# A change to a kernel

A Trainium2 kernel in Tile. Each change is traced through the code before it is run; then its result is given, and at the end why.

## The inputs

From the reference program:

~~~python
D_MODEL = 1024
BATCH = 1
SEQ = 1024
DEPTH = 2
N_MEM = 256
XA_HEADS = 4
XA_HEAD_DIM = D_MODEL // XA_HEADS
GM_CHUNK = 128
GM_INNER = D_MODEL
GM_GROUPS = 8
GM_GROUP_DIM = GM_INNER // GM_GROUPS
RW_HEAD_DIM = 64
RW_HEADS = D_MODEL // RW_HEAD_DIM
RW_DECAY_LORA = max(32, int(round(1.8 * D_MODEL ** 0.5 / 32)) * 32)
RW_AAA_LORA = max(32, int(round(1.8 * D_MODEL ** 0.5 / 32)) * 32)
RW_MV_LORA = max(32, int(round(1.3 * D_MODEL ** 0.5 / 32)) * 32)
RW_GATE_LORA = max(32, int(round(0.6 * D_MODEL ** 0.8 / 32)) * 32)
RW_GN_EPS = 64e-5
NORM_EPS = 1e-12
D_FF = -(-8 * D_MODEL // (3 * 256)) * 256
RMS_EPS = 1e-6
LN_EPS = 1e-5
kernel_name = "gmlp_rwkv7_interleaved_memxattn_sandwich"
_first_inputs = setup_inputs
_narrow_inputs = setup_inputs
~~~

The reference program's inputs, by name, type and shape:

~~~text
x: float32 [1, 1024, 1024]
mem: float32 [1, 256, 1024]
norm_gains: float32 [2, 6, 1024]
mem_norm_gains: float32 [2, 1024]
xa_wq: float32 [2, 1024, 1024]
xa_wkv: float32 [2, 1024, 2048]
xa_wo: float32 [2, 1024, 1024]
ffn_w_in: float32 [2, 1024, 5632]
ffn_w_out: float32 [2, 2816, 1024]
gm_w_in: float32 [1, 1024, 2048]
gm_b_in: float32 [1, 2048]
gm_ln_g: float32 [1, 1024]
gm_ln_b: float32 [1, 1024]
gm_w_s: float32 [1, 8, 128, 128]
gm_b_s: float32 [1, 8, 128]
gm_w_out: float32 [1, 1024, 1024]
rw_mix: float32 [1, 6, 1024]
rw_w_rkv: float32 [1, 3, 1024, 1024]
rw_w0: float32 [1, 1024]
rw_w1: float32 [1, 1024, 64]
rw_w2: float32 [1, 64, 1024]
rw_a0: float32 [1, 1024]
rw_a1: float32 [1, 1024, 64]
rw_a2: float32 [1, 64, 1024]
rw_g1: float32 [1, 1024, 160]
rw_g2: float32 [1, 160, 1024]
rw_k_k: float32 [1, 1024]
rw_k_a: float32 [1, 1024]
rw_r_k: float32 [1, 16, 64]
rw_ln_g: float32 [1, 1024]
rw_ln_b: float32 [1, 1024]
rw_w_o: float32 [1, 1024, 1024]
rw_v0: float32 [0, 1024]
rw_v1: float32 [0, 1024, 32]
rw_v2: float32 [0, 32, 1024]
~~~

## The kernel

This version passes the check below. Parts that the changes do not touch are left out, as marked.

~~~python
from contextlib import ExitStack
import concourse.bass as bass
import concourse.tile as tile
from concourse import mybir
from concourse.masks import make_identity
F32 = mybir.dt.float32
F32R = mybir.dt.float32r
BF16 = mybir.dt.bfloat16
AF = mybir.ActivationFunctionType
ALU = mybir.AluOpType
AX = mybir.AxisListType
PSUM = bass.MemoryType.PSUM
P = 128
S = 1024
D = 1024
KD = D // P
NT = S // P
D_FF = 2816
RMS_EPS = 1e-6
LN_EPS = 1e-5
class Trunk:
    def __init__(self, tc, ctx, I):
        self.tc, self.nc, self.I = tc, tc.nc, I
        nc = self.nc
        ep = ctx.enter_context
        self.const = ep(tc.tile_pool(name="const", bufs=1))
        self.sm = ep(tc.tile_pool(name="sm", bufs=20))
        self.ps = ep(tc.tile_pool(name="ps", bufs=8, space=PSUM))
        self.A = ep(tc.tile_pool(name="A", bufs=32))
        self.ident = self.const.tile([P, P], F32, name="ident")
        make_identity(nc, self.ident)
        self.junk = self.const.tile([P, 512], BF16, name="junk")
# ... lines 33 to 36 left out
    def open_main(self, wr, wp, t4):
        self.main = ExitStack()
        ep = self.main.enter_context
        self.wr = ep(self.tc.tile_pool(name="wr", bufs=wr))
        self.wp = ep(self.tc.tile_pool(name="wp", bufs=wp))
        self.t4 = ep(self.tc.tile_pool(name="t4", bufs=t4))
        self.gb = ep(self.tc.tile_pool(name="gb", bufs=2))
    def close_main(self):
        self.main.close()
    def later(self, task):
        self.tasks.append(task)
    def tick(self, n=1):
        for _ in range(n):
            if self.tasks:
                try:
                    next(self.tasks[0])
                except StopIteration:
                    self.tasks.pop(0)
    def drain(self):
        while self.tasks:
            self.tick()
    def x(self, half):
        while half not in self.xT:
            assert self.tasks
            self.tick()
        return self.xT[half]
    def order(self, n, lead):
        return [(m, 0) for m in range(lead)] + [(m, 1) for m in range(lead)] + [(m, h) for m in range(lead, n) for h in range(2)]
    def a32(self):
        return self.A.tile([P, D], F32, name="a", tag="a")
    def a32r(self):
        return self.A.tile([P, D], F32R, name="a", tag="a")
    def bank(self):
        return self.ps.tile([P, 512], F32, name="ps", tag="ps")
    def small(self, n=1):
        return self.sm.tile([P, n], F32, name="sm", tag="sm")
    def tmp(self):
        return self.t4.tile([P, D], F32, name="t4", tag="t4")
    def dram(self, shape, dtype=F32):
        self.ndram += 1
        return self.tc.dram_tile(shape, dtype, name=f"scr{self.ndram}")
    def split(self, hi, lo, src):
        self.nc.scalar.copy(hi, src)
        self.nc.vector.tensor_sub(lo, src, hi)
    def wsplit(self, dma_pairs):
        nc = self.nc
        raw = self.wr.tile([P, D], F32, name="wr", tag="wr")
        for dst, src in dma_pairs(raw):
            nc.sync.dma_start(dst, src)
        hi = self.wp.tile([P, D], F32R, name="wh", tag="wh")
        lo = self.wp.tile([P, D], F32R, name="wl", tag="wl")
        self.split(hi, lo, raw)
        return hi, lo
    def wcols(self, w, c0):
        def f(raw):
            return [(raw.rearrange("p (k c) -> p k c", k=KD),
                     w[:, c0:c0 + P].rearrange("(k p) c -> p k c", p=P))]
        hi, lo = self.wsplit(f)
        return hi.rearrange("p (k c) -> p k c", k=KD), lo.rearrange("p (k c) -> p k c", k=KD)
    def wrows(self, w, r0, c0=0):
        return self.wsplit(lambda raw: [(raw, w[r0:r0 + P, c0:c0 + D])])
    def mm3(self, out, ah, al, bh, bl, start, stop):
        nc = self.nc
        nc.tensor.matmul(out, lhsT=ah, rhs=bh, start=start, stop=False)
        nc.tensor.matmul(out, lhsT=ah, rhs=bl, start=False, stop=False)
        nc.tensor.matmul(out, lhsT=al, rhs=bh, start=False, stop=stop)
    def wrows2(self, w, r0, c0):
        def f(raw):
            return [(raw.rearrange("p (k c) -> p k c", k=2),
                     w[r0:r0 + 2 * P, c0:c0 + 512].rearrange("(k p) c -> p k c", p=P))]
        hi, lo = self.wsplit(f)
        return hi.rearrange("p (k c) -> p k c", k=2), lo.rearrange("p (k c) -> p k c", k=2)
    def proj_cols(self, w, xT, n=512, rate=1):
        ps = self.bank()
        wh, wl = w
        xh, xl = xT
        for k in range(KD):
            self.mm3(ps[:, :n], wh[:, k, :], wl[:, k, :], xh[k], xl[k], k == 0, k == KD - 1)
            if k % 4 == 3:
                self.tick(rate)
        return ps
    def rows_pass(self, xT, half, w, c0, evac, rate=1):
        xh, xl = xT
        for c in range(2):
            banks = [self.bank() for _ in range(4)]
            for kk in range(KD // 2):
                wh, wl = self.wrows2(w, kk * 2 * P, c0 + c * 512)
                for k2 in range(2):
                    k = 2 * kk + k2
                    for t in range(4):
                        ts_ = slice(t * P, (t + 1) * P)
                        self.mm3(banks[t], xh[k][:, ts_], xl[k][:, ts_], wh[:, k2, :], wl[:, k2, :], k == 0, k == KD - 1)
                    self.tick(rate)
            for t in range(4):
                evac(c, half * 4 + t, banks[t])
    def chunks(self):
        out = []
        for _ in range(2):
            tl = [self.a32r() for _ in range(KD // 2)]
            out.append([tl[k // 2][:, (k % 2) * 512:(k % 2) * 512 + 512] for k in range(KD)])
        return out
    def rstd(self, ss, scale, eps):
        nc = self.nc
        n = ss.shape[1]
        v = self.small(n)
        nc.vector.tensor_scalar(v, ss, scale, eps, op0=ALU.mult, op1=ALU.add)
        s = self.small(n)
        nc.scalar.activation(s, v, AF.Sqrt)
# ... lines 145 to 147 left out
        nc.vector.tensor_mul(t, r, r)
        nc.vector.tensor_mul(t, t, v)
        nc.vector.tensor_scalar(t, t, -0.5, 1.5, op0=ALU.mult, op1=ALU.add)
        o = self.small(n)
        nc.vector.tensor_mul(o, r, t)
        return o
    def gain_bc(self, row):
        g = self.gb.tile([P, D], F32, name="gb", tag="gb")
        self.nc.sync.dma_start(g, row.partition_broadcast(P))
        return g
    def sumsq(self, ss, src):
        for c in range(2):
            self.nc.scalar.activation(self.junk, src[:, c * 512:c * 512 + 512], AF.Square, accum_out=ss[:, c:c + 1])
    def sums(self, n):
        s = self.small(2 * n)
        return s, s.rearrange("p (c n) -> p c n", c=2)
    def rstd2(self, s, n, scale, eps):
        self.nc.vector.tensor_add(s[:, 0:n], s[:, 0:n], s[:, n:2 * n])
        return self.rstd(s[:, 0:n], scale, eps)
    def turn(self, half, xs):
        nc = self.nc
        if self.fp32_in:
            if not self.hF:
                self.hF = [self.a32() for _ in range(KD)]
            out = self.hF
        else:
            out = self.chunks()
        for k in range(KD):
            ps = self.bank()
            for t in (3, 2, 1, 0):
                nc.tensor.transpose(ps[:, t * P:(t + 1) * P], xs[t][:, k * P:(k + 1) * P], self.ident)
            if self.fp32_in:
                nc.scalar.copy(out[k][:, half * 512:half * 512 + 512], ps)
            else:
                self.split(out[0][k], out[1][k], ps)
            yield
        self.xT[half] = out
    def start(self, x, g):
        self.xT = {}
        def task(half):
            nc = self.nc
            xs = []
            s, s3 = self.sums(4)
            for i in range(4):
                t = half * 4 + i
                a = self.a32()
                nc.sync.dma_start(a, x[t * P:(t + 1) * P, :])
                xs.append(a)
            yield
            for i in range(4):
                self.sumsq(s3[:, :, i], xs[i])
            yield
            r = self.rstd2(s, 4, 1.0 / D, RMS_EPS)
            for i in range(4):
                nc.vector.scalar_tensor_tensor(out=xs[i], in0=xs[i], scalar=r[:, i:i + 1], in1=g, op0=ALU.mult, op1=ALU.mult)
            yield
            yield from self.turn(half, xs)
        for half in range(2):
            self.later(task(half))
    def closer(self, gpost_row, xin, xout, gpre_row):
        nc = self.nc
        gpost = self.gain_bc(gpost_row)
        gpre = None if gpre_row is None else self.gain_bc(gpre_row)
        self.xT, self.hF = {}, []
        fp32_in = self.fp32_in
        def close(tiles, hs, s):
            n = len(tiles)
            xr = []
            for t in tiles:
                xr.append(self.tmp())
                nc.sync.dma_start(xr[-1], xin[t * P:(t + 1) * P, :])
            yield
            r = self.rstd2(s, n, 1.0 / D, RMS_EPS)
            yield
            s, s3 = self.sums(n)
            for i, t in enumerate(tiles):
                nc.vector.scalar_tensor_tensor(out=xr[i], in0=hs[i], scalar=r[:, i:i + 1], in1=xr[i], op0=ALU.mult, op1=ALU.add)
                nc.sync.dma_start(xout[t * P:(t + 1) * P, :], xr[i])
                if gpre is not None:
                    self.sumsq(s3[:, :, i], xr[i])
                yield
            if gpre is None:
                return
            r = self.rstd2(s, n, 1.0 / D, RMS_EPS)
            yield
            for i in range(n):
                nc.vector.scalar_tensor_tensor(out=hs[i], in0=xr[i], scalar=r[:, i:i + 1], in1=gpre, op0=ALU.mult, op1=ALU.mult)
            yield
            self.fp32_in = fp32_in
            yield from self.turn(tiles[0] // 4, hs)
        close.gpost, close.follow = gpost, gpre is not None
        return close
    def out_rows(self, xT, w, close, rate=1):
        nc = self.nc
        for half in range(2):
            hs = []
            s, s3 = self.sums(4)
            def evac(c, t, ps):
                i = t % 4
                if c == 0:
                    hs.append(self.a32())
                cs = slice(c * 512, c * 512 + 512)
                nc.scalar.activation(self.junk, ps, AF.Square, accum_out=s3[:, c:c + 1, i])
                nc.vector.tensor_mul(hs[i][:, cs], ps, close.gpost[:, cs])
            self.rows_pass(xT(half), half, w, 0, evac, rate)
            self.later(close(range(half * 4, half * 4 + 4), hs, s))
    def ffn(self, w_in, w_out, mk_close):
        nc = self.nc
        y = None
        sizes = [2] * 9 + [4]
        m0 = 0
        for gi, size in enumerate(sizes):
            first, last = gi == 0, gi == len(sizes) - 1
            group, ws, hf = [], [], []
            for m, half in self.order(size, size if first else 0):
                if half == 0:
                    ws.append((self.wcols(w_in, (m0 + m) * P), self.wcols(w_in, D_FF + (m0 + m) * P)))
                    hf.append(self.tmp())
                    group.append((self.a32r(), self.a32r()))
                sl = slice(half * 512, half * 512 + 512)
                pg = self.proj_cols(ws[m][0], self.x(half))
                pu = self.proj_cols(ws[m][1], self.x(half))
                h = hf[m][:, sl]
                nc.scalar.activation(h, pg, AF.Silu)
                nc.vector.tensor_mul(h, h, pu)
                if first:
                    self.split(group[m][0][:, sl], group[m][1][:, sl], h)
                elif half == 1:
                    self.split(*group[m], hf[m])
            group = [(hh, hl, self.wrows(w_out, (m0 + m) * P)) for m, (hh, hl) in enumerate(group)]
            m0 += size
            if first:
                y = [self.a32() for _ in range(NT)]
            if last:
                close = mk_close()
                n = 4 if close.follow else 1
            for t in range(NT):
                ts_ = slice(t * P, (t + 1) * P)
                if last and t % n == 0:
                    s, s3 = self.sums(n)
                for c in range(2):
                    cs = slice(c * 512, c * 512 + 512)
                    ps = self.bank()
                    for i, (hh, hl, (wh, wl)) in enumerate(group):
                        self.mm3(ps, hh[:, ts_], hl[:, ts_], wh[:, cs], wl[:, cs], i == 0, i == size - 1)
                    if first:
                        nc.vector.tensor_copy(y[t][:, cs], ps)
                    else:
                        nc.vector.tensor_add(y[t][:, cs], ps, y[t][:, cs])
                    if last:
                        nc.scalar.activation(self.junk, y[t][:, cs], AF.Square, accum_out=s3[:, c:c + 1, t % n])
                        nc.vector.tensor_mul(y[t][:, cs], y[t][:, cs], close.gpost[:, cs])
                    self.tick()
                if last and t % n == n - 1:
                    self.later(close(range(t - n + 1, t + 1), y[t - n + 1:t + 1], s))
    def params(self, parts):
        nc = self.nc
        n = sum(a.shape[0] for a in parts)
        rows = self.tmp()
        at = 0
        for a in parts:
            nc.sync.dma_start(rows[at:at + a.shape[0], 0:P], a)
            at += a.shape[0]
        ps = self.bank()
        nc.tensor.transpose(ps[:, :n], rows[:n, 0:P], self.ident[:n, :n])
        out = self.const.tile([P, n], F32, name="pcol")
        nc.vector.tensor_copy(out, ps[:, :n])
        return out
    def gmlp(self, w_in, b_in, ln_b, w_s, b_s, w_out, bu, lng, mk_close):
        nc = self.nc
        ws = self.tmp()
        wsv = ws.rearrange("t (g s) -> t g s", g=KD)
        nc.sync.dma_start(wsv, w_s.rearrange("g t s -> t g s"))
        nc.gpsimd.affine_select(out=wsv, in_=wsv, pattern=[[0, KD], [-1, P]], base=0, channel_multiplier=1,
                                compare_op=ALU.is_ge, fill=0.0)
        wt = self.tmp()
        wth, wtl = self.a32r(), self.a32r()
        for j in range(2):
            ps = self.bank()
            for i in range(4):
                g = 4 * j + i
                nc.tensor.transpose(ps[:, i * P:(i + 1) * P], ws[:, g * P:(g + 1) * P], self.ident)
            js = slice(j * 512, j * 512 + 512)
            nc.vector.tensor_copy(wt[:, js], ps)
            self.split(wth[:, js], wtl[:, js], wt[:, js])
        q = self.a32()
        lb = self.gain_bc(ln_b)
        bs = self.gain_bc(b_s.rearrange("g t -> (g t)"))
        for j in range(2):
            ps = self.bank()
            for i in range(4):
                gs = slice((4 * j + i) * P, (4 * j + i + 1) * P)
                nc.tensor.matmul(ps[:, i * P:(i + 1) * P], lhsT=lb[:, gs], rhs=wt[:, gs], start=True, stop=True)
            js = slice(j * 512, j * 512 + 512)
            nc.vector.tensor_add(q[:, js], ps, bs[:, js])
        bv = self.gain_bc(b_in[D:])
        mixed = [self.a32() for _ in range(KD)]
        def gate(half, vs):
            s = self.small(4)
            for i in range(4):
                nc.scalar.activation(vs[i], vs[i], AF.Gelu, accum_out=s[:, i:i + 1])
                yield
            nm = self.small(4)
            nc.vector.tensor_scalar_mul(nm, s, -1.0 / D)
            ss, ss3 = self.sums(4)
            for i in range(4):
                for c in range(2):
                    nc.scalar.activation(self.junk, vs[i][:, c * 512:c * 512 + 512], AF.Square, bias=nm[:, i:i + 1],
                                         accum_out=ss3[:, c:c + 1, i])
            yield
            r = self.rstd2(ss, 4, 1.0 / D, LN_EPS)
            yield
            for i in range(4):
                nc.vector.tensor_scalar(vs[i], vs[i], nm[:, i:i + 1], r[:, i:i + 1], op0=ALU.add, op1=ALU.mult)
                vh, vl = self.a32r(), self.a32r()
                self.split(vh, vl, vs[i])
                yield
                ts_ = slice((half * 4 + i) * P, (half * 4 + i + 1) * P)
                for j in range(2):
                    pm = self.bank()
                    for g4 in range(4):
                        gs = slice((4 * j + g4) * P, (4 * j + g4 + 1) * P)
                        self.mm3(pm[:, g4 * P:(g4 + 1) * P], vh[:, gs], vl[:, gs], wth[:, gs], wtl[:, gs], True, True)
                    for g4 in range(4):
                        g = 4 * j + g4
                        nc.vector.scalar_tensor_tensor(out=mixed[g][:, ts_], in0=pm[:, g4 * P:(g4 + 1) * P], scalar=lng[:, g:g + 1],
                                                       in1=q[:, g * P:(g + 1) * P], op0=ALU.mult, op1=ALU.add)
                    yield
        for half in range(2):
            vs = []
            def evac(c, t, ps):
                cs = slice(c * 512, c * 512 + 512)
                if c == 0:
                    vs.append(self.tmp())
                nc.vector.tensor_add(vs[t % 4][:, cs], ps, bv[:, cs])
            self.rows_pass(self.x(half), half, w_in, D, evac)
            self.later(gate(half, vs))
        prod = [self.chunks(), self.chunks()]
        ws = []
        for m, half in self.order(KD, 4):
            if half == 0:
                ws.append(self.wcols(w_in, m * P))
            elif m == 0:
                self.drain()
            ps = self.proj_cols(ws[m], self.x(half))
            nc.scalar.activation(ps, ps, AF.Gelu, bias=bu[:, m:m + 1])
            f = mixed[m][:, half * 512:half * 512 + 512]
            nc.vector.tensor_mul(f, f, ps)
            if half == 1:
                for i in range(2):
                    self.split(prod[i][0][m], prod[i][1][m], mixed[m][:, i * 512:i * 512 + 512])
        self.out_rows(lambda half: prod[half], w_out, mk_close())
    def mem_kv(self, mem, g_row, wkv):
        nc = self.nc
        gm = self.a32()
        nc.sync.dma_start(gm, g_row.partition_broadcast(P))
        ms = []
        s, s3 = self.sums(2)
        for t in range(2):
            a = self.a32()
            nc.sync.dma_start(a, mem[t * P:(t + 1) * P, :])
            self.sumsq(s3[:, :, t], a)
            ms.append(a)
        r = self.rstd2(s, 2, 1.0 / D, RMS_EPS)
        for t in range(2):
            nc.vector.scalar_tensor_tensor(out=ms[t], in0=ms[t], scalar=r[:, t:t + 1], in1=gm, op0=ALU.mult, op1=ALU.mult)
        mh = [self.a32r() for _ in range(2)]
        ml = [self.a32r() for _ in range(2)]
        for j in range(4):
            ps = self.bank()
            for i in range(2):
                k = 2 * j + i
                for t in range(2):
                    nc.tensor.transpose(ps[:, i * 256 + t * P:i * 256 + (t + 1) * P], ms[t][:, k * P:(k + 1) * P], self.ident)
            js = slice((j % 2) * 512, (j % 2) * 512 + 512)
            self.split(mh[j // 2][:, js], ml[j // 2][:, js], ps)
        mk = lambda tl, k: tl[k // 4][:, (k % 4) * 256:(k % 4) * 256 + 256]
        kv = self.dram([4, P, 2, 1024])
        for h in range(4):
            kt = self.t4.tile([P, 2, 512], F32R, name="t4", tag="t4")
            for dt in range(2):
                ps = self.proj_cols(self.wcols(wkv, (2 * h + dt) * P), [[mk(x, k) for k in range(KD)] for x in (mh, ml)], 256)
                ds = slice(dt * 256, dt * 256 + 256)
                self.split(kt[:, 0, ds], kt[:, 1, ds], ps[:, :256])
            nc.gpsimd.dma_start(kv[h, :, :, 0:512], kt)
        banks = [[self.bank() for _ in range(2)] for _ in range(2)]
        for k in range(KD):
            wh, wl = self.wrows(wkv, k * P, D)
            for mt in range(2):
                a = slice(mt * P, (mt + 1) * P)
                for c in range(2):
                    cs = slice(c * 512, c * 512 + 512)
                    self.mm3(banks[mt][c], mk(mh, k)[:, a], mk(ml, k)[:, a], wh[:, cs], wl[:, cs], k == 0, k == KD - 1)
            self.tick()
        for mt in range(2):
            vt = [self.t4.tile([P, 4, 256], F32R, name="t4", tag="t4") for _ in range(2)]
            for c in range(2):
                self.split(*[v[:, 2 * c:2 * c + 2, :].rearrange("p h d -> p (h d)") for v in vt], banks[mt][c])
            for i in range(2):
                nc.gpsimd.dma_start(kv[:, :, i, 512 + mt * 256:512 + mt * 256 + 256].rearrange("h p d -> p h d"), vt[i])
        return kv
    def xattn(self, kv, wq, wo, mk_close):
        nc = self.nc
        q, ws = [], []
        for m, half in self.order(KD, 4):
            if half == 0:
                ws.append(self.wcols(wq, m * P))
                q.append(self.a32())
            ps = self.proj_cols(ws[m], self.x(half))
            nc.scalar.copy(q[m][:, half * 512:half * 512 + 512], ps)
        self.drain()
        oc = [[[], []], [[], []]]
        scale = 1.0 / 16.0
        def load(half, h):
            kvh, kvl = self.a32r(), self.a32r()
            nc.gpsimd.dma_start(kvh, kv[h, :, 0])
            nc.gpsimd.dma_start(kvl, kv[h, :, 1])
            qh, ql = self.a32r(), self.a32r()
            for dt in range(2):
                ds = slice(dt * 512, dt * 512 + 512)
                self.split(qh[:, ds], ql[:, ds], q[2 * h + dt][:, half * 512:half * 512 + 512])
            return {"kv": (kvh, kvl), "q": (qh, ql)}
        def scores(T, tp):
            kvh, kvl = T["kv"]
            qh, ql = T["q"]
            if tp == 0:
                T["p"] = self.tmp()
            ps = self.bank()
            for i in range(2):
                for dt in range(2):
                    ts_ = slice(dt * 512 + (tp * 2 + i) * P, dt * 512 + (tp * 2 + i + 1) * P)
                    ms = slice(dt * 256, dt * 256 + 256)
                    self.mm3(ps[:, i * 256:i * 256 + 256], qh[:, ts_], ql[:, ts_], kvh[:, ms], kvl[:, ms], dt == 0, dt == 1)
            mx, nm, sm, rs = [self.small(2) for _ in range(4)]
            nc.vector.tensor_reduce(mx, ps.rearrange("p (i m) -> p i m", i=2), axis=AX.X, op=ALU.max)
# ... lines 483 to 490 left out
        def turn(T, tp):
            if tp == 0:
                T["pt"] = [self.a32r().rearrange("p (m t) -> p m t", m=2) for _ in range(2)]
            p = T["p"][:, tp * 512:tp * 512 + 512]
            pt = self.bank()
            for mc in range(2):
                for i in range(2):
                    nc.tensor.transpose(pt[:, mc * 256 + i * P:mc * 256 + (i + 1) * P],
                                        p[:, i * 256 + mc * P:i * 256 + (mc + 1) * P], self.ident)
            ds = slice(tp * 256, tp * 256 + 256)
            self.split(T["pt"][0][:, :, ds], T["pt"][1][:, :, ds], pt.rearrange("p (m t) -> p m t", m=2))
# ... lines 502 to 531 left out
        for _ in heads(0):
            pass
        self.later(heads(1))
        def xT(half):
            if half == 1:
                self.drain()
            return oc[half]
        self.out_rows(xT, wo, mk_close(), 2)
    def rwkv_consts(self, pool):
        nc = self.nc
        self.mask = pool.tile([P, 2, 1, 64], F32, name="mask")
        nc.gpsimd.memset(self.mask, 1.0)
        for r in (0, 64):
            for c, base in ((0, -1), (1, 0)):
                v = self.mask[r:r + 64, c, 0, :]
                nc.gpsimd.affine_select(out=v, in_=v, pattern=[[1, 64]], base=base, channel_multiplier=-1,
                                        compare_op=ALU.is_ge, fill=0.0)
        self.chunk_on = pool.tile([P, 512], BF16, name="chunk_on")
        nc.gpsimd.memset(self.chunk_on, 1.0)
        nc.gpsimd.memset(self.chunk_on.rearrange("p (c t) -> p c t", t=64)[:, :, 0:1], 0.0)
    def mixed(self, half, i, kk, C):
        nc = self.nc
        lo = half * 512
# ... lines 555 to 565 left out
    def shifted(self, out, half, i, C):
        xh, xl = [], []
        for kk in range(KD // 2):
            for x, y in zip((xh, xl), self.mixed(half, i, kk, C)):
                x += [y[:, :512], y[:, 512:]]
            yield
        out[half] = xh, xl
    def lora_in(self, w, c0, n, reps):
        m = reps * n
        def f(raw):
            v = raw[:, 0:KD * m].rearrange("p (k c) -> p k c", k=KD)
            return [(v[:, :, r * n:r * n + n], w[:, c0:c0 + n].rearrange("(k p) c -> p k c", p=P)) for r in range(reps)]
        nc = self.nc
        raw = self.wr.tile([P, D], F32, name="wr", tag="wr")
        for dst, src in f(raw):
            nc.sync.dma_start(dst, src)
        hi = self.wp.tile([P, D], F32R, name="wh", tag="wh")
        lo = self.wp.tile([P, D], F32R, name="wl", tag="wl")
        self.split(hi[:, :KD * m], lo[:, :KD * m], raw[:, :KD * m])
        return [x[:, :KD * m].rearrange("p (k c) -> p k c", k=KD) for x in (hi, lo)]
    def lora_stack(self, w, r0, n):
        nc = self.nc
        raw = self.wr.tile([P, D], F32, name="wr", tag="wr")
        for r in range(2):
            nc.sync.dma_start(raw[r * n:r * n + n, :], w[r0:r0 + n, :])
        st = self.a32r()
        nc.scalar.copy(st[0:2 * n, :], raw[0:2 * n, :])
        nc.vector.tensor_sub(st[n:2 * n, :], raw[n:2 * n, :], st[n:2 * n, :])
        return st
# ... lines 595 to 608 left out
        for ps, (w, n, reps, func, hi, lo) in zip(banks, parts):
# ... lines 610 to 618 left out
    def rwkv_keys(self, W, C, d, half, x):
# ... lines 620 to 639 left out
        ps = self.bank()
# ... lines 641 to 644 left out
        nc.sync.dma_start(d["rn"][:, sl], rn[0:16, :512])
    def rwkv_cols(self, w, d, half, x, rate=1):
        nc = self.nc
        for m in range(KD):
            rt = self.tmp()[:, :512]
            ps = self.proj_cols(self.wcols(w, m * P), x, rate=rate)
            nc.scalar.copy(rt, ps)
            nc.sync.dma_start(d[m, :, half * 512:half * 512 + 512], rt)
    def rwkv_rows(self, w, d, half, x):
        nc = self.nc
        vs = []
        def evac(c, t, ps):
            if c == 0:
                vs.append(self.tmp())
            v = vs[t % 4]
            nc.scalar.copy(v[:, c * 512:c * 512 + 512], ps)
            if c == 1:
                nc.sync.dma_start(d[t * P:(t + 1) * P, :], v)
        self.rows_pass(x, half, w, 0, evac)
    def rwkv_project(self, W, C, before_last, D_):
# ... lines 665 to 669 left out
        self.sel = self.const.tile([P, 2], F32, name="sel")
# ... lines 671 to 690 left out
        G = {}
        def gate():
            wA = self.lora_in(W["g1"], 0, P, 1)
            wB = self.lora_in(W["g1"], P, 32, 2)
            gt = G["t"] = [self.a32r() for _ in range(4)]
            for half in range(2):
                yield from self.lora_mid(half, 5, C, [(wA, P, 1, AF.Sigmoid, gt[0], gt[1]), (wB, 32, 2, AF.Sigmoid, gt[2], gt[3])])
        xs = [{}, {}, {}]
# ... lines 699 to 702 left out
        for _ in self.shifted(xs[0], 0, 1, C):
            pass
        for u, (j, half) in enumerate(units):
# ... lines 706 to 723 left out
        def gate_out():
            gh, gl, gh2, gl2 = G["t"]
            g2h, g2l = self.wrows(W["g2"], 0)
            st = self.lora_stack(W["g2"], P, 32)
            for m in range(KD):
                ms = slice(m * P, (m + 1) * P)
                o = self.tmp()
                for half in range(2):
                    sl = slice(half * 512, half * 512 + 512)
                    ps = self.bank()
                    self.mm3(ps, g2h[:, ms], g2l[:, ms], gh[:, sl], gl[:, sl], True, False)
                    nc.tensor.matmul(ps, lhsT=st[0:64, ms], rhs=gh2[0:64, sl], start=False, stop=False)
                    nc.tensor.matmul(ps, lhsT=st[0:32, ms], rhs=gl2[0:32, sl], start=False, stop=True)
                    nc.scalar.copy(o[:, sl], ps)
                nc.sync.dma_start(d["g"][m], o)
                self.tick(2)
        return d, gate_out
    def rwkv_prep(self, R, B, pi, p, half, d, C):
        nc = self.nc
        T = B["T"][pi] = {}
        sl = slice(half * 512, half * 512 + 512)
        ck = lambda x: x.rearrange("p (c t) -> p c t", t=64)
        tt = lambda: R["tt"].tile([P, 512], F32, name="tt", tag="tt")
        ld = {}
        for n in ("sig", "k", "rn", "a", "r"):
            x = ld[n] = R["ld"].tile([P, 512], F32, name="ld", tag="ld")
# ... lines 750 to 773 left out
        T["D"] = R["D"].tile([P, 9], F32, name="D", tag="D")
        nc.vector.tensor_mul(T["D"][:, 0:7], ck(ee)[:, 0:7, 63], em[:, 1:8])
        nc.vector.tensor_copy(T["D"][:, 7:8], ck(ee)[:, 7, 63:64])
        nc.vector.tensor_copy(T["D"][:, 8:9], em[:, 0:1])
        AR = T["AR"] = self.A.tile([P, 8, 2, 64], F32, name="ar", tag="a")
        trans = lambda shape: R["bk"].tile(shape, F32, name="bk", tag="bk") if "bk" in R else self.A.tile(shape, F32, name="bk", tag="a")
        BK = trans([P, 8, 2, 64])
# ... lines 781 to 790 left out
        T["bo"] = R["D"].tile([P, 8], F32, name="bo", tag="bo")
        nc.scalar.copy(T["bo"], pb[:, 0:8])
        GA = trans([P, 2, 8, 64])
        T["GR"] = self.A.tile([P, 2, 8, 64], F32, name="gr", tag="a")
        T["BT"] = self.A.tile([P, 8, P], F32, name="bt", tag="a")
# ... lines 796 to 816 left out
        UV = T["UV"] = self.A.tile([P, 8, 2, 64], F32, name="uv", tag="a")
# ... lines 818 to 827 left out
    def rwkv_batch(self):
        return {"T": [None] * 4,
                "D1": self.dram([2, 4, 2, 8, 32, 32]),
                "D2": self.dram([2, 4, 2, 8, 32, 32]),
                "D3": self.dram([4, 2, 8, 32, 32]), "D4": self.dram([4, 2, 8, 32, 32])}
    def rwkv_solve(self, R, B):
        nc = self.nc
        fl = lambda x: x.rearrange("b p h c i t -> (b p h c) (i t)")
        A = R["inv"].tile([P, 32, 32], F32, name="invA", tag="invA")
        nc.sync.dma_start(A.rearrange("p i t -> p (i t)"), fl(B["D1"]))
        Z = R["inv"].tile([P, 32, 32], F32, name="invZ", tag="invZ")
        nc.gpsimd.memset(Z, 0.0)
        nc.gpsimd.memset(Z.rearrange("p i t -> p (i t)")[:, 0:1024:33], 1.0)
        yield
        pend = None
        for i in range(31):
            for t in range(i + 1, min(i + 3, 32)):
                nc.vector.scalar_tensor_tensor(out=Z[:, 0:i + 1, t], in0=Z[:, 0:i + 1, i], scalar=A[:, i, t:t + 1], in1=Z[:, 0:i + 1, t],
                                               op0=ALU.mult, op1=ALU.add)
            if pend:
                nc.vector.tensor_add(pend[0], pend[0], pend[1])
                pend = None
            n = 29 - i
            if n > 0:
                pr = R["inv"].tile([P, 256], F32, name="invP", tag="invP", bufs=3)[:, 0:(i + 1) * n].rearrange("p (j t) -> p j t", j=i + 1)
                nc.gpsimd.tensor_mul(pr, Z[:, 0:i + 1, i:i + 1].broadcast_to([P, i + 1, n]),
                                     A[:, i:i + 1, i + 3:32].broadcast_to([P, i + 1, n]))
                pend = Z[:, 0:i + 1, i + 3:32], pr
            yield
        X = R["inv"].tile([64, 32, 32], F32, name="invX", tag="invA")
        nc.gpsimd.tensor_copy(X, Z[0:64].rearrange("p j t -> p t j"))
        nc.sync.dma_start(fl(B["D2"]), Z.rearrange("p i t -> p (i t)"))
        nc.sync.dma_start(B["D3"].rearrange("p h c i t -> (p h c) (i t)"), X.rearrange("p i t -> p (i t)"))
        yield
    def rwkv_merge(self, R, B):
        nc = self.nc
        for pi, T in enumerate(B["T"]):
            r0 = 64 * (pi % 2)
            if r0 == 0:
                zt = R["z"].tile([P, 2, 8, 64], F32, name="z", tag="z")
# ... lines 868 to 870 left out
            x1 = R["x1"].tile([32, 2, 2, 8, 32], F32, name="x1", tag="x1")
# ... lines 872 to 883 left out
            tt = R["x1"].tile([P, 512], F32, name="x1t", tag="x1t")
# ... lines 885 to 894 left out
    def rwkv_chunks(self, R, B, ps_, half, states):
        nc = self.nc
        Ts = B["T"]
        for pi, p in enumerate(ps_):
            if half == 0:
                states[p] = [R["st"].tile([P, P], F32, name="s", tag=f"s{p}", bufs=2) for _ in range(2)]
# ... lines 901 to 906 left out
        for c in range(8):
            for pi, p in enumerate(ps_):
                T = Ts[pi]
                AR, UV, Z, BT, GR = T["AR"], T["UV"], T["Z"], T["BT"], T["GR"]
# ... lines 911 to 915 left out
                rs = R["st"].tile([P, P], F32, name="rs", tag="rs", bufs=4)
# ... lines 917 to 936 left out
                if not last:
# ... lines 938 to 942 left out
                    else:
                        ds = R["st"].tile([P, P], F32, name="ds", tag="ds", bufs=4)
# ... lines 945 to 951 left out
    def rwkv_post(self, R, B, pi, p, half, d, C):
        nc = self.nc
        T = B["T"][pi]
        sl = slice(half * 512, half * 512 + 512)
        ld = lambda n: R["ld"].tile([P, 512], F32, name=n, tag="ld")
        vt, g = ld("vt"), ld("g")
# ... lines 958 to 975 left out
        ps = self.bank()
        for t in range(4):
            nc.tensor.transpose(ps[:, t * P:(t + 1) * P], yc[:, t * P:(t + 1) * P], self.ident)
        nc.scalar.activation(z, ps, AF.Identity, scale=C["ln_g"][:, p:p + 1], bias=C["ln_b"][:, p:p + 1])
        pv = self.bank()
        for t in range(4):
            nc.tensor.transpose(pv[:, t * P:(t + 1) * P], vt[:, t * P:(t + 1) * P], self.ident)
        nc.vector.tensor_add(z, z, pv)
        nc.gpsimd.tensor_mul(z, z, g)
        nc.sync.dma_start(d["z"][p, :, sl], z)
        yield
    def rwkv(self, W, C, filler, mk_close):
        nc = self.nc
        batches = [(ps_, half) for half in range(2) for ps_ in ((0, 1, 2, 3), (4, 5, 6, 7))]
        B = [self.rwkv_batch() for _ in batches]
        R, states = {}, {}
        stack = ExitStack()
        def pool(n, bufs):
            R[n] = stack.enter_context(self.tc.tile_pool(name="r" + n, bufs=bufs))
        def prep(b):
            for pi, p in enumerate(batches[b][0]):
                yield from self.rwkv_prep(R, B[b], pi, p, batches[b][1], D_[0], C)
        def chunks(b):
            yield from self.rwkv_merge(R, B[b])
            yield from self.rwkv_chunks(R, B[b], *batches[b], states)
        def post(b):
            for pi, p in enumerate(batches[b][0]):
                yield from self.rwkv_post(R, B[b], pi, p, batches[b][1], D_[0], C)
                B[b]["T"][pi] = None
        def run(*gens, rate=1):
            for g in gens:
                for _ in g:
                    self.tick(rate)
        D_ = []
        def before_last():
            self.close_main()
            for n, bufs in (("ld", 6), ("tt", 4), ("inv", 1), ("D", 8)):
                pool(n, bufs)
            self.rwkv_consts(stack.enter_context(self.tc.tile_pool(name="rconst", bufs=1)))
            self.open_main(2, 3, 2)
            self.later(prep(0))
        d, gate_out = self.rwkv_project(W, C, before_last, D_)
        self.drain()
        self.later(self.rwkv_solve(R, B[0]))
        gate_out()
        filler()
        self.drain()
        self.close_main()
        for n, bufs in (("bk", 4), ("z", 2), ("x1", 1), ("st", 1)):
            pool(n, bufs)
        self.later(prep(1))
        run(chunks(0), rate=2)
        self.drain()
        self.later(self.rwkv_solve(R, B[1]))
        run(post(0), prep(2))
        self.drain()
        self.later(self.rwkv_solve(R, B[2]))
        run(chunks(1), post(1), prep(3))
        self.drain()
        self.later(self.rwkv_solve(R, B[3]))
        run(chunks(2), post(2))
        self.drain()
        run(chunks(3), post(3))
        stack.close()
        self.open_main(3, 5, 4)
        zc = []
        for half in range(2):
            xh, xl = self.chunks()
            for kk in range(KD // 2):
                t = self.tmp()
                nc.sync.dma_start(t.rearrange("p (k t) -> p k t", k=2),
                                  d["z"][2 * kk:2 * kk + 2, :, half * 512:half * 512 + 512].rearrange("k p t -> p k t"))
                for k2 in range(2):
                    self.split(xh[2 * kk + k2], xl[2 * kk + k2], t[:, k2 * 512:k2 * 512 + 512])
            zc.append((xh, xl))
        self.out_rows(lambda half: zc[half], W["o"], mk_close())
    def rwkv_params(self, cols):
        nc = self.nc
        C = {"mix": cols[:, 0:48]}
        for i, n in enumerate(("w0", "a0", "k_k", "k_a", "r_k", "ln_g", "ln_b")):
            C[n] = cols[:, 48 + 8 * i:56 + 8 * i]
        C["omm"] = self.const.tile([P, 48], F32, name="omm")
        nc.vector.tensor_scalar(C["omm"], C["mix"], -1.0, 1.0, op0=ALU.mult, op1=ALU.add)
        C["omka"] = self.const.tile([P, KD], F32, name="omka")
        nc.vector.tensor_scalar(C["omka"], C["k_a"], -1.0, 1.0, op0=ALU.mult, op1=ALU.add)
        return C
def trunk(tc, ctx, I, out):
    T = Trunk(tc, ctx, I)
    ng = I["norm_gains"]
    rows = lambda a: a.rearrange("(m p) -> m p", p=P)
    cols = T.params([rows(I["gm_b_in"][0][:D]), rows(I["gm_ln_g"][0]), I["rw_mix"][0].rearrange("i (m p) -> (i m) p", p=P)]
                    + [rows(I["rw_" + n][0]) for n in ("w0", "a0", "k_k", "k_a")]
                    + [rows(I["rw_r_k"][0].rearrange("h n -> (h n)"))]
                    + [rows(I["rw_" + n][0]) for n in ("ln_g", "ln_b")])
    C = T.rwkv_params(cols[:, 16:])
    W = {"rkv": I["rw_w_rkv"][0], "o": I["rw_w_o"][0]}
    for n in ("w1", "w2", "a1", "a2", "g1", "g2"):
        W[n] = I["rw_" + n][0]
    xs = [I["x"][0]] + [T.dram([S, D]) for _ in range(5)] + [out[0]]
    gains = [ng[i, j] for i in range(2) for j in range(6)] + [None]
    def mk(n):
        def f():
            T.fp32_in = n == 2
            return T.closer(gains[2 * n + 1], xs[n], xs[n + 1], gains[2 * n + 2])
        return f
    T.start(xs[0], T.gain_bc(gains[0]))
    kvs = [T.mem_kv(I["mem"][0], I["mem_norm_gains"][0], I["xa_wkv"][0])]
    for i in range(2):
        if i == 0:
            T.gmlp(I["gm_w_in"][0], I["gm_b_in"][0], I["gm_ln_b"][0], I["gm_w_s"][0], I["gm_b_s"][0], I["gm_w_out"][0],
                   cols[:, 0:8], cols[:, 8:16], mk(0))
        else:
            T.rwkv(W, C, lambda: kvs.append(T.mem_kv(I["mem"][0], I["mem_norm_gains"][1], I["xa_wkv"][1])), mk(3))
        T.xattn(kvs[i], I["xa_wq"][i], I["xa_wo"][i], mk(3 * i + 1))
        T.ffn(I["ffn_w_in"][i], I["ffn_w_out"][i], mk(3 * i + 2))
    T.drain()
    T.close_main()
_INS = ["x", "mem", "norm_gains", "mem_norm_gains", "xa_wq", "xa_wkv", "xa_wo", "ffn_w_in", "ffn_w_out",
        "gm_w_in", "gm_b_in", "gm_ln_g", "gm_ln_b", "gm_w_s", "gm_b_s", "gm_w_out",
        "rw_mix", "rw_w_rkv", "rw_w0", "rw_w1", "rw_w2", "rw_a0", "rw_a1", "rw_a2", "rw_g1", "rw_g2",
        "rw_k_k", "rw_k_a", "rw_r_k", "rw_ln_g", "rw_ln_b", "rw_w_o"]
def kernel(**inputs):
# ... lines 1098 to 1101 left out
    arrays, I = {}, {}
    for name in _INS:
        a = np.ascontiguousarray(inputs[name])
        arrays[f"in_{name}"] = a
        I[name] = nc.dram_tensor(f"in_{name}", a.shape, mybir.dt.from_np(a.dtype), kind="ExternalInput").ap()
    out = nc.dram_tensor("out", (1, S, D), F32, kind="ExternalOutput").ap()
    with tile.TileContext(nc, schedule_with_timeline_sim=True) as tc, ExitStack() as ctx:
        trunk(tc, ctx, I, out)
    r = run_bass_kernel_spmd(nc, [arrays], core_ids=[0])
    return r.results[0]["out"]
~~~

## The check

Each version is built for the chip and then run in the instruction-level simulator with its race detector on. The run must end, and the outputs must be finite and agree with the reference within bounds. A version can fail by a data race, a semaphore race, a deadlock, NaN or inf, wrong values, a read of memory that it has not written, or a refusal by the build. The simulator fills memory that was never written with NaN and refuses most reads of bytes that still belong to an earlier tile. Tile gives a tile its slot at its first write; tiles of one tag take their slots in the order in which the code first writes them, while other ready work may be reordered; a deadlock over slots is found when the kernel is built.

## Change 1, to the kernel above

~~~diff
--- before.py
+++ after.py
@@ -187,7 +187,6 @@
         def task(half):
             nc = self.nc
             xs = []
-            s, s3 = self.sums(4)
             for i in range(4):
                 t = half * 4 + i
                 a = self.a32()
@@ -195,12 +194,11 @@
                 xs.append(a)
             yield
             for i in range(4):
-                self.sumsq(s3[:, :, i], xs[i])
-            yield
-            r = self.rstd2(s, 4, 1.0 / D, RMS_EPS)
-            for i in range(4):
-                nc.vector.scalar_tensor_tensor(out=xs[i], in0=xs[i], scalar=r[:, i:i + 1], in1=g, op0=ALU.mult, op1=ALU.mult)
-            yield
+                s, s3 = self.sums(1)
+                self.sumsq(s3[:, :, 0], xs[i])
+                r = self.rstd2(s, 1, 1.0 / D, RMS_EPS)
+                nc.vector.scalar_tensor_tensor(out=xs[i], in0=xs[i], scalar=r, in1=g, op0=ALU.mult, op1=ALU.mult)
+                yield
             yield from self.turn(half, xs)
         for half in range(2):
             self.later(task(half))
@@ -239,17 +237,20 @@
         return close
     def out_rows(self, xT, w, close, rate=1):
         nc = self.nc
+        x = xT(0)
         for half in range(2):
             hs = []
             s, s3 = self.sums(4)
-            def evac(c, t, ps):
+            def evac(c, t, ps, hs=hs, s3=s3):
                 i = t % 4
                 if c == 0:
                     hs.append(self.a32())
                 cs = slice(c * 512, c * 512 + 512)
                 nc.scalar.activation(self.junk, ps, AF.Square, accum_out=s3[:, c:c + 1, i])
                 nc.vector.tensor_mul(hs[i][:, cs], ps, close.gpost[:, cs])
-            self.rows_pass(xT(half), half, w, 0, evac, rate)
+            self.rows_pass(x, half, w, 0, evac, rate)
+            if half == 0:
+                x = xT(1)
             self.later(close(range(half * 4, half * 4 + 4), hs, s))
     def ffn(self, w_in, w_out, mk_close):
         nc = self.nc
@@ -297,7 +298,7 @@
                     if last:
                         nc.scalar.activation(self.junk, y[t][:, cs], AF.Square, accum_out=s3[:, c:c + 1, t % n])
                         nc.vector.tensor_mul(y[t][:, cs], y[t][:, cs], close.gpost[:, cs])
-                    self.tick()
+                    self.tick(2 if last else 1)
                 if last and t % n == n - 1:
                     self.later(close(range(t - n + 1, t + 1), y[t - n + 1:t + 1], s))
     def params(self, parts):
@@ -313,36 +314,43 @@
         out = self.const.tile([P, n], F32, name="pcol")
         nc.vector.tensor_copy(out, ps[:, :n])
         return out
-    def gmlp(self, w_in, b_in, ln_b, w_s, b_s, w_out, bu, lng, mk_close):
-        nc = self.nc
-        ws = self.tmp()
-        wsv = ws.rearrange("t (g s) -> t g s", g=KD)
-        nc.sync.dma_start(wsv, w_s.rearrange("g t s -> t g s"))
-        nc.gpsimd.affine_select(out=wsv, in_=wsv, pattern=[[0, KD], [-1, P]], base=0, channel_multiplier=1,
-                                compare_op=ALU.is_ge, fill=0.0)
-        wt = self.tmp()
-        wth, wtl = self.a32r(), self.a32r()
-        for j in range(2):
-            ps = self.bank()
-            for i in range(4):
-                g = 4 * j + i
-                nc.tensor.transpose(ps[:, i * P:(i + 1) * P], ws[:, g * P:(g + 1) * P], self.ident)
-            js = slice(j * 512, j * 512 + 512)
-            nc.vector.tensor_copy(wt[:, js], ps)
-            self.split(wth[:, js], wtl[:, js], wt[:, js])
-        q = self.a32()
-        lb = self.gain_bc(ln_b)
-        bs = self.gain_bc(b_s.rearrange("g t -> (g t)"))
-        for j in range(2):
-            ps = self.bank()
-            for i in range(4):
-                gs = slice((4 * j + i) * P, (4 * j + i + 1) * P)
-                nc.tensor.matmul(ps[:, i * P:(i + 1) * P], lhsT=lb[:, gs], rhs=wt[:, gs], start=True, stop=True)
-            js = slice(j * 512, j * 512 + 512)
-            nc.vector.tensor_add(q[:, js], ps, bs[:, js])
+    def gmlp(self, w_in, b_in, ln_b, w_s, b_s, w_out, bu, lng, between, mk_close):
+        nc = self.nc
+        E = {}
+        def setup():
+            ws = self.tmp()
+            wsv = ws.rearrange("t (g s) -> t g s", g=KD)
+            nc.sync.dma_start(wsv, w_s.rearrange("g t s -> t g s"))
+            nc.gpsimd.affine_select(out=wsv, in_=wsv, pattern=[[0, KD], [-1, P]], base=0, channel_multiplier=1,
+                                    compare_op=ALU.is_ge, fill=0.0)
+            wt = self.tmp()
+            wth, wtl = self.a32r(), self.a32r()
+            for j in range(2):
+                ps = self.bank()
+                for i in range(4):
+                    g = 4 * j + i
+                    nc.tensor.transpose(ps[:, i * P:(i + 1) * P], ws[:, g * P:(g + 1) * P], self.ident)
+                js = slice(j * 512, j * 512 + 512)
+                nc.vector.tensor_copy(wt[:, js], ps)
+                self.split(wth[:, js], wtl[:, js], wt[:, js])
+            q = self.a32()
+            lb = self.gain_bc(ln_b)
+            bs = self.gain_bc(b_s.rearrange("g t -> (g t)"))
+            for j in range(2):
+                ps = self.bank()
+                for i in range(4):
+                    gs = slice((4 * j + i) * P, (4 * j + i + 1) * P)
+                    nc.tensor.matmul(ps[:, i * P:(i + 1) * P], lhsT=lb[:, gs], rhs=wt[:, gs], start=True, stop=True)
+                js = slice(j * 512, j * 512 + 512)
+                nc.vector.tensor_add(q[:, js], ps, bs[:, js])
+            E["w"] = wth, wtl, q
+            yield
         bv = self.gain_bc(b_in[D:])
-        mixed = [self.a32() for _ in range(KD)]
         def gate(half, vs):
+            if half == 0:
+                E["mixed"] = [self.a32() for _ in range(KD)]
+            mixed = E["mixed"]
+            wth, wtl, q = E["w"]
             s = self.small(4)
             for i in range(4):
                 nc.scalar.activation(vs[i], vs[i], AF.Gelu, accum_out=s[:, i:i + 1])
@@ -381,6 +389,9 @@
                     vs.append(self.tmp())
                 nc.vector.tensor_add(vs[t % 4][:, cs], ps, bv[:, cs])
             self.rows_pass(self.x(half), half, w_in, D, evac)
+            if half == 0:
+                between()
+                self.later(setup())
             self.later(gate(half, vs))
         prod = [self.chunks(), self.chunks()]
         ws = []
@@ -391,13 +402,14 @@
                 self.drain()
             ps = self.proj_cols(ws[m], self.x(half))
             nc.scalar.activation(ps, ps, AF.Gelu, bias=bu[:, m:m + 1])
+            mixed = E["mixed"]
             f = mixed[m][:, half * 512:half * 512 + 512]
             nc.vector.tensor_mul(f, f, ps)
             if half == 1:
                 for i in range(2):
                     self.split(prod[i][0][m], prod[i][1][m], mixed[m][:, i * 512:i * 512 + 512])
         self.out_rows(lambda half: prod[half], w_out, mk_close())
-    def mem_kv(self, mem, g_row, wkv):
+    def mem_in(self, mem, g_row, out):
         nc = self.nc
         gm = self.a32()
         nc.sync.dma_start(gm, g_row.partition_broadcast(P))
@@ -406,25 +418,34 @@
         for t in range(2):
             a = self.a32()
             nc.sync.dma_start(a, mem[t * P:(t + 1) * P, :])
-            self.sumsq(s3[:, :, t], a)
             ms.append(a)
+        yield
+        for t in range(2):
+            self.sumsq(s3[:, :, t], ms[t])
+        yield
         r = self.rstd2(s, 2, 1.0 / D, RMS_EPS)
         for t in range(2):
             nc.vector.scalar_tensor_tensor(out=ms[t], in0=ms[t], scalar=r[:, t:t + 1], in1=gm, op0=ALU.mult, op1=ALU.mult)
+        yield
         mh = [self.a32r() for _ in range(2)]
         ml = [self.a32r() for _ in range(2)]
         for j in range(4):
             ps = self.bank()
             for i in range(2):
                 k = 2 * j + i
-                for t in range(2):
+                for t in (1, 0):
                     nc.tensor.transpose(ps[:, i * 256 + t * P:i * 256 + (t + 1) * P], ms[t][:, k * P:(k + 1) * P], self.ident)
             js = slice((j % 2) * 512, (j % 2) * 512 + 512)
             self.split(mh[j // 2][:, js], ml[j // 2][:, js], ps)
+            yield
+        out += [mh, ml]
+    def mem_kv(self, mem, wkv):
+        nc = self.nc
+        mh, ml = mem
         mk = lambda tl, k: tl[k // 4][:, (k % 4) * 256:(k % 4) * 256 + 256]
         kv = self.dram([4, P, 2, 1024])
         for h in range(4):
-            kt = self.t4.tile([P, 2, 512], F32R, name="t4", tag="t4")
+            kt = self.A.tile([P, 2, 512], F32R, name="a", tag="a")
             for dt in range(2):
                 ps = self.proj_cols(self.wcols(wkv, (2 * h + dt) * P), [[mk(x, k) for k in range(KD)] for x in (mh, ml)], 256)
                 ds = slice(dt * 256, dt * 256 + 256)
@@ -440,7 +461,7 @@
                     self.mm3(banks[mt][c], mk(mh, k)[:, a], mk(ml, k)[:, a], wh[:, cs], wl[:, cs], k == 0, k == KD - 1)
             self.tick()
         for mt in range(2):
-            vt = [self.t4.tile([P, 4, 256], F32R, name="t4", tag="t4") for _ in range(2)]
+            vt = [self.A.tile([P, 4, 256], F32R, name="a", tag="a") for _ in range(2)]
             for c in range(2):
                 self.split(*[v[:, 2 * c:2 * c + 2, :].rearrange("p h d -> p (h d)") for v in vt], banks[mt][c])
             for i in range(2):
@@ -1014,20 +1035,19 @@
             self.rwkv_consts(stack.enter_context(self.tc.tile_pool(name="rconst", bufs=1)))
             self.open_main(2, 3, 2)
             self.later(prep(0))
+        filler()
         d, gate_out = self.rwkv_project(W, C, before_last, D_)
         self.drain()
         self.later(self.rwkv_solve(R, B[0]))
         gate_out()
-        filler()
-        self.drain()
         self.close_main()
         for n, bufs in (("bk", 4), ("z", 2), ("x1", 1), ("st", 1)):
             pool(n, bufs)
-        self.later(prep(1))
-        run(chunks(0), rate=2)
+        run(prep(1))
         self.drain()
         self.later(self.rwkv_solve(R, B[1]))
-        run(post(0), prep(2))
+        run(chunks(0), post(0))
+        run(prep(2))
         self.drain()
         self.later(self.rwkv_solve(R, B[2]))
         run(chunks(1), post(1), prep(3))
@@ -1079,13 +1099,22 @@
             return T.closer(gains[2 * n + 1], xs[n], xs[n + 1], gains[2 * n + 2])
         return f
     T.start(xs[0], T.gain_bc(gains[0]))
-    kvs = [T.mem_kv(I["mem"][0], I["mem_norm_gains"][0], I["xa_wkv"][0])]
+    kvs = []
+    mem = {}
+    def mem_in(i):
+        mem[i] = []
+        T.later(T.mem_in(I["mem"][0], I["mem_norm_gains"][i], mem[i]))
+    def mem_kv(i):
+        while not mem[i]:
+            T.tick()
+        kvs.append(T.mem_kv(mem[i], I["xa_wkv"][i]))
     for i in range(2):
+        mem_in(i)
         if i == 0:
             T.gmlp(I["gm_w_in"][0], I["gm_b_in"][0], I["gm_ln_b"][0], I["gm_w_s"][0], I["gm_b_s"][0], I["gm_w_out"][0],
-                   cols[:, 0:8], cols[:, 8:16], mk(0))
+                   cols[:, 0:8], cols[:, 8:16], lambda: mem_kv(0), mk(0))
         else:
-            T.rwkv(W, C, lambda: kvs.append(T.mem_kv(I["mem"][0], I["mem_norm_gains"][1], I["xa_wkv"][1])), mk(3))
+            T.rwkv(W, C, lambda: mem_kv(1), mk(3))
         T.xattn(kvs[i], I["xa_wq"][i], I["xa_wo"][i], mk(3 * i + 1))
         T.ffn(I["ffn_w_in"][i], I["ffn_w_out"][i], mk(3 * i + 2))
     T.drain()
~~~

### Trace

1. The hunks in order.
- `start.task`: one `sums(1)` and `rstd2` per tile (tag `sm`), with a yield per tile.
- `out_rows`: `x = xT(1)` is fetched before `later(close)`, and `evac` binds `hs` and `s3` by default arguments.
- `ffn`: two ticks per step in the last group.
- `gmlp`: the `ws`, `wt`, `wth`, `wtl`, `q` work becomes the task `setup`. `mixed` is allocated inside `gate` when half is 0. `between()` and `later(setup())` come after the half-0 `rows_pass`.
- `mem_in` is a task; `mem_kv` takes its result, and `kt` and `vt` move from tag `t4` to tag `a`.
- `rwkv`: `filler()` comes first, and prep(1), chunks(0), post(0), prep(2) are reordered.
- `trunk`: queues `mem_in` and waits on `mem[i]`.

2. `start.task`. `sums(1)` gives a [128,2] tile viewed as (p, 2, 1). `sumsq` receives `s3[:, :, 0]`, shape [128,2], and writes columns 0 and 1. `rstd2(s, 1, ...)` adds s[:,0:1] and s[:,1:2] and returns [128,1], which serves as `scalar=r`. Both columns are written before the add.

3. `out_rows`. Does the early `xT(1)` miss work? In `xattn`, half 1 calls `self.drain()`, and heads(1) was queued before `out_rows`, so it is complete. close(0) is queued after, so it is not drained early. In `gmlp`, `xT` is a plain lookup of `prod`. Closed by `self.later(heads(1))` standing before `self.out_rows(xT, wo, mk_close(), 2)`.

4. `mem_in` and `mem_kv`. `out += [mh, ml]` runs on the `next` that raises StopIteration, and `while not mem[i]: T.tick()` reaches it. start(0), start(1) and `mem_in` leave the queue in that order, so after `between()` no task remains. `kt` as [P,2,512] F32R is 4 KiB, the slot size of tag `a`. At that point tag `a` holds 16 for xT, 4 for mh and ml, and a few others of 32. No shortage.

5. `gmlp`, tag `gb` with 2 slots. The order of first writes is now g, bv, lb, bs. g is free once both start tasks are done. bv lives until the half-1 evacuation. bs needs lb's slot; lb's readers are two sets of matmuls into two banks, neither waiting for bs, so lb can free. This closes through reordering.

6. `gmlp`, tag `t4`. `vs` of half 0 holds four `t4` tiles when `setup` asks for `ws` and `wt`. A `vs` tile frees at `self.split(vh, vl, vs[i])`, and `vh` has tag `a`, first written after `wth` in code order; `wth` needs `wt`, which needs `ws`. With four `t4` slots this would be a cycle. The first `open_main` lies in the omitted lines of `__init__`, so the slot count is not shown; the reopening `open_main(3, 5, 4)` is only a hint. This stays possible, not proven.

7. `gmlp`, `mixed`: who writes its bytes before the first read? The first reader is `nc.vector.tensor_mul(f, f, ps)` with f = mixed[0][:, 0:512], at (m, half) = (0, 0). `order(8, 4)` begins (0,0),(1,0),(2,0),(3,0),(0,1). `self.drain()` is called only at half 1, m = 0. So gate(0) must be complete by tick count alone.

8. The steps of gate(0), one per tick: 1 to 4 the Gelus; 5 `nm` and squares; 6 `rstd2`; then for each i three: split, j = 0, j = 1. So i = 0 takes 7, 8, 9; i = 1 takes 10 to 12; i = 2 takes 13 to 15; i = 3 takes 16, 17, 18. Columns 384:512 of mixed[0..3] are written at step 17, and those of mixed[4..7] at 18.

9. Ticks available. The half-1 `rows_pass` ticks once per k2: 2 c x 4 kk x 2 = 16. Then `proj_cols` for m = 0 ticks at k = 3 and k = 7, so 2 more: 18 before the multiply. In the version before, gate(0) headed the queue throughout and got all 18, which exactly covers step 18. That agrees with the passing code.

10. After the change the queue at the start of that `rows_pass` is setup, gate(0). Tick 1 runs the whole of `setup` up to its `yield`. Tick 2 calls `next` again, catches StopIteration and only pops. Ticks 3 to 16 give gate steps 1 to 14. gate(1) is queued behind. The 2 ticks in `proj_cols` for m = 0 give steps 15 and 16. Step 16 is only the split for i = 3.

11. Could another tick come in between? `self.x(0)` finds its key and does not tick; `wcols` does not tick; `between()` ran before `later(setup())`. `drain` is not reached. So the multiply for m = 0 is emitted with mixed[0][:, 0:384] written and mixed[0][:, 384:512] not written by anything in that tile. Is the name present? `E["mixed"]` was set at gate step 1, so no KeyError hides this. For m = 1 the next 2 ticks supply steps 17 and 18, so mixed[1] to mixed[3] are complete. One [128,128] block is affected.

12. What follows: dependencies go by program order, so nothing holds the multiply for a write emitted later. It reads 128 columns of a slot of tag `a` that are either never written or left by an earlier tile. Step 17 then overwrites them without the gate factor. This does not depend on any schedule.

13. `rwkv`. The four A-tag tiles shown per pair (AR, GR, BT, UV) make 16 per batch; prep(1) beside batch 0 makes 32, as when prep(1) ran during chunks(0). `run(prep(1))` ticks solve(0), and `self.drain()` precedes chunks(0); solve(1) is drained before chunks(1); prep(2) follows post(0). The order of producers holds in the printed lines; parts of prep and chunks are left out.

14. Weighing: step 6 would stop the build if the hidden slot count is four, but it rests on an omitted line. Steps 10 to 12 are certain from printed lines: the multiply on mixed[0] reads 128 columns before their write. The forecast is a refused read of unwritten or foreign bytes, with a slot deadlock at build as the alternative.

Verdict before the run: it reads memory that it has not written, or goes out of bounds (chance of passing: 4 in 100).

### Result

The version deadlocked.

~~~text
DeadlockException: Deadlock detected!
Tile t4_1172 (needed by I-1173, InstDMACopy from kernel.py::323) is waiting for a slot of tag 't4' (without tag= or offset=, a tile's tag is its name) of pool 't4' (bufs=4); all of that tag's slots are held by t4_484, t4_486, t4_488, t4_490.
Tile gb_1197 (needed by I-1198, InstDMACopy from kernel.py::156) is waiting for a slot of tag 'gb' (without tag= or offset=, a tile's tag is its name) of pool 'gb' (bufs=2); all of that tag's slots are held by gb_113, gb_1195.
Tile wh_1659 (needed by I-1661, InstTensorCopy from kernel.py::79) is waiting for a slot of tag 'wh' (without tag= or offset=, a tile's tag is its name) of pool 'wp' (bufs=5); all of that tag's slots are held by wh_1364, wh_1416, wh_1468, wh_1532, wh_1604.
Tile wr_2099 (needed by I-2100, InstDMACopy from kernel.py::85) is waiting for a slot of tag 'wr' (without tag= or offset=, a tile's tag is its name) of pool 'wr' (bufs=3); all of that tag's slots are held by wr_1657, wr_1724, wr_1759.
If the tiles on a line above must be live at the same time, raise bufs= for their tag or give some of them another tag.
  line 1137, in kernel: with tile.TileContext(nc, schedule_with_timeline_sim=True) as tc, ExitStack() as ctx:
~~~

## Trying a fix

Step 6 found it: `t4_484` to `t4_490` are the half-0 `vs`, filling `bufs=4`, and `t4_1172` is `ws`, which `setup` asks for from `t4`. Steps 10 to 12 name a second fault, still hidden: `setup` takes two of the 18 ticks that `gate(0)` needs.

~~~diff
--- before.py
+++ after.py
@@ -319,10 +319,10 @@
         E = {}
         def setup():
-            ws = self.tmp()
+            ws = self.a32()
             wsv = ws.rearrange("t (g s) -> t g s", g=KD)
             nc.sync.dma_start(wsv, w_s.rearrange("g t s -> t g s"))
             nc.gpsimd.affine_select(out=wsv, in_=wsv, pattern=[[0, KD], [-1, P]], base=0, channel_multiplier=1,
                                     compare_op=ALU.is_ge, fill=0.0)
-            wt = self.tmp()
+            wt = self.a32()
             wth, wtl = self.a32r(), self.a32r()
             for j in range(2):
@@ -345,5 +345,4 @@
                 nc.vector.tensor_add(q[:, js], ps, bs[:, js])
             E["w"] = wth, wtl, q
-            yield
         bv = self.gain_bc(b_in[D:])
         def gate(half, vs):
@@ -392,5 +391,5 @@
             if half == 0:
                 between()
-                self.later(setup())
+                setup()
             self.later(gate(half, vs))
         prod = [self.chunks(), self.chunks()]
~~~

`ws` and `wt` no longer wait for `vs`. Tag `a` then holds 16 for `xT`, at most 5 from `setup`, 8 `mixed` and 2 for `vh` and `vl`: 31 of 32. With `setup` called directly, the queue holds only `gate(0)`, whose 18 steps meet 18 ticks. `bs` needs the slot of `lb`, whose matmuls fill two banks without it. The main risk left is the reordered `rwkv`, where two batches fill all 32 slots and some lines are left out. Chance of passing: 77 in 100.

The patched version passed the check.

The pass confirms that the patch cures the fault: no `vs` tile stands in the way of `ws` any more. The reordered `rwkv` also passes. No run tested the direct `setup()` alone, so the tick shortage rests on the count; the patched version was not run on a chip. The patch gives up `setup` as a queued task. The first multiply reads `mixed[0]`, whose last block step 17 of `gate(0)` writes, so 18 ticks leave one to spare; a wait for the end of `gate(0)` would be sturdier.

## Why change 1 failed

Tile first-writes the tiles of one tag in code order, so a tile taken behind full slots closes a cycle when their release leads back to it. Before the change `ws` and `wt` were taken ahead of any `vs`, which protected them. The second rule: a read orders itself only after writes already emitted, so a producer driven by ticks must already have run every step that writes the bytes read; `gate(0)` once headed the queue.

On a chip. The build stops while the instructions are being ordered, so no program exists and nothing reaches a chip.

The trace in hindsight. Step 14 went wrong. Step 6 had traced the real cycle link by link, but left it "possible, not proven" for want of the first slot count, and step 14 ranked it below the early read. A build deadlock is met before any read is simulated. The message gives wr 3, wp 5, t4 4, the numbers of the printed `self.open_main(3, 5, 4)`. The count decides it: a fifth slot would take `ws`, and `wt` could take that slot over once the eight transposes, which go to two banks and do not wait for `wt`, have read `ws`. Moving `kt` and `vt` out of `t4` in the same change also pointed to a scarce tag.

Step 5 stands only if `wt` can be written; its release of `lb` hangs on step 6. The patched version passes with `bv`, `lb` and `bs` still sharing the two `gb` slots, which bears out its reading of that tag.

Step 7 asks slightly too much: the multiplies before the `drain` read only `mixed[0]` to `mixed[3]`, which are complete at gate step 17, so `gate(0)` need not be complete by tick count. Steps 8 to 12 recount correctly: 16 + 2 ticks, two spent on `setup`, 16 left where the first multiply needs 17 of the 18 gate steps. The build stopped before that second fault could show. The patched version calls `setup()` directly, so it takes no tick.

To carry over. When setup work moves behind tiles that hold every slot of its tag, follow each holder's last reader to the tile it writes, and check whether that tile's tag order leads back to the moved work. Rank a slot cycle ahead of a bad read, because the build meets it first.
